# A change to a kernel

A Trainium2 kernel in raw Bass for eight cores. Each change is traced through the code before it is run; then its result is given, and at the end why.

## The inputs

From the reference program:

~~~python
D_MODEL = 2048
BATCH = 1
SEQ = 512
DEPTH = 1
CHUNK = 64
MIX_WIDTH = D_MODEL
HG_HEADS = 8
HG_HEAD_DIM = 128
HG_WIDTH = HG_HEADS * HG_HEAD_DIM
ATT_HEADS = 8
ATT_HEAD_DIM = 128
ATT_WIDTH = ATT_HEADS * ATT_HEAD_DIM
LEFT_CHUNKS = 8
BAND = (LEFT_CHUNKS + 1) * CHUNK
REL_CLIP = 128
D_FF = 5632
CONV_WIDTH = 3
PLE_DIM = 256
EPS = 1e-6
IN_SPLITS = (HG_WIDTH, HG_WIDTH, HG_WIDTH, HG_WIDTH, ATT_WIDTH, ATT_WIDTH, ATT_WIDTH)
IN_COLS = sum(IN_SPLITS)
kernel_name = "hybrid_hgrn2_chunkattn_convffn_ple"
_drawn_inputs = setup_inputs
def setup_inputs(seed: int = 0) -> dict:
    key = jax.random.key(seed)
    ks = jax.random.split(key, 20)
    f32 = jnp.float32
    nrm = lambda k, shape, s: jax.random.normal(k, shape, f32) * s
    return {
        "x": nrm(ks[0], (BATCH, SEQ, D_MODEL), 1.0),
        "p": nrm(ks[1], (DEPTH, BATCH, SEQ, PLE_DIM), 1.0),
        "norm_mix": 1.0 + nrm(ks[2], (DEPTH, D_MODEL), 0.02),
        "w_in": nrm(ks[3], (DEPTH, D_MODEL, IN_COLS), D_MODEL ** -0.5),
        "lb_logits": nrm(ks[4], (DEPTH + 1, HG_WIDTH), 0.5),
        "hg_norm": 1.0 + nrm(ks[5], (DEPTH, HG_HEAD_DIM), 0.02),
        "rel_bias": nrm(ks[6], (DEPTH, ATT_HEADS, 2 * REL_CLIP + 1), 0.5),
        "w_out": nrm(ks[7], (DEPTH, MIX_WIDTH, D_MODEL), MIX_WIDTH ** -0.5),
        "norm_ffn": 1.0 + nrm(ks[8], (DEPTH, D_MODEL), 0.02),
        "w_up": nrm(ks[9], (DEPTH, D_MODEL, 2 * D_FF), D_MODEL ** -0.5),
        "conv_w": nrm(ks[10], (DEPTH, CONV_WIDTH, 2 * D_FF), CONV_WIDTH ** -0.5),
        "conv_b": nrm(ks[11], (DEPTH, 2 * D_FF), 0.02),
        "w_down": nrm(ks[12], (DEPTH, D_FF, D_MODEL), D_FF ** -0.5),
        "norm_ple": 1.0 + nrm(ks[13], (DEPTH, D_MODEL), 0.02),
        "w_ple_gate": nrm(ks[14], (DEPTH, D_MODEL, D_MODEL), D_MODEL ** -0.5),
        "w_ple_proj": nrm(ks[15], (DEPTH, PLE_DIM, D_MODEL), PLE_DIM ** -0.5),
        "final_norm": 1.0 + nrm(ks[16], (D_MODEL,), 0.02),
    }
def setup_inputs(seed=0):
    import zlib
    import numpy as np
    out = dict(_drawn_inputs(seed))
    spreads = {}
    factors = {'norm_mix': 4.549,
     'hg_norm': 5.919,
     'norm_ffn': 12.469,
     'conv_b': 12.382,
     'norm_ple': 200.0,
     'final_norm': 24.528,
     'p': 8.0,
     'w_ple_gate': 8.0,
     'w_ple_proj': 8.0}
    for name, (base, spread) in spreads.items():
        noise = np.random.default_rng([zlib.crc32(name.encode()), seed]).standard_normal(out[name].shape)
        drawn = base * np.exp(spread * noise) if base else spread * noise
        out[name] = __import__('jax').numpy.asarray(drawn.astype(out[name].dtype))
    for name, factor in factors.items():
        out[name] = (out[name] * factor).astype(out[name].dtype)
    return out
~~~

## The kernel

This version passes the check below. Parts that the changes do not touch are left out, as marked.

~~~python
from contextlib import ExitStack
import concourse.bass as bass
from concourse import mybir
F32 = mybir.dt.float32
F32R = mybir.dt.float32r
U32 = mybir.dt.uint32
ALU = mybir.AluOpType
ACT = mybir.ActivationFunctionType
AX = mybir.AxisListType
CORES = 8
P = 128
S = 512
D = 2048
KT = D // P
HEADS = 8
OWN = S // CORES
HALO = 2
T = OWN + HALO
ST = S // P
HIST = S - P
Q0 = P - T
FFT = 5632 // P
PK = 2
EPS = 1e-6
LOWEST = -3.3895314e38
LEVELS = 8
GH = 4
# ... lines 28 to 34 stand in the diff
AHEAD = NHIGH - 1
DC = D // S
UC = FFT // 4
OWN_PARTS = [("AQ", 0), ("AQ", 1), ("OG", 0), ("OG", 1), ("RQ", 0), ("RQ", 1)]
OF = []
_own = [(_kind, _c, _k) for _kind, _c in OWN_PARTS for _k in range(8)]
OF += [("K", _h, _k) for _k in range(2) for _h in range(2)]
for (_kind, _h), _follow in zip([(_kind, _h) for _kind in "KF" for _h in range(HEADS)][2:],
                                [(0, 4), (4, 3)] + [(3, 2), (2, 3), (2, 2)] * 2 + [(3, 2), (4, 0)] + [(0, 0)] * 4):
    for _k in range(2):
        OF.append((_kind, _h, _k))
        OF += [_own.pop(0) for _ in range(_follow[_k])]
assert not _own
for _kind, _count, _halves in [
        ("V", 4, 8),
        ("O", DC, KT // 2),
        ("U", 2 * UC, KT // 2),
        ("D", DC, FFT // 2),
        ("G", DC, KT // 2)]:
    for _c in range(_count):
        OF += [(_kind, _c, _k) for _k in range(_halves)]
        if (_kind, _c) == ("D", 0):
            OF += [("E", _e, _k) for _e in range(DC) for _k in range(PK // 2)]
FIRST, LAST = {}, {}
for _n, (_kind, _c, _) in enumerate(OF):
    FIRST.setdefault((_kind, _c), _n)
    LAST[_kind, _c] = _n
HALVES = len(OF)
WHOLE = {("G", 0, 5), ("G", 1, 5), ("G", 2, 3), ("G", 2, 6), ("G", 3, 4), ("G", 3, 5)}
SPLIT_HALVES = [_n for _n in range(HALVES) if OF[_n] not in WHOLE]
SPLITS = {_n: _i for _i, _n in enumerate(SPLIT_HALVES)}
MIXER = FIRST["O", 0]
def step_after(n, us):
    left = us
    while left > 0:
        n += 1
        left -= 5.2 if OF[n][0] in "KFV" else 1.4
    return n
OWN_TURNS = [(kind, step_after(LAST[kind, c], 1.0), c) for kind, c in OWN_PARTS]
RQ_AT = OWN_PARTS.index(("RQ", 0))
AQ_T = [at for kind, at, _ in OWN_TURNS if kind == "AQ"]
SC_AT, PT_AT = [], []
KEYS_AT = []
for _h in range(HEADS):
    SC_AT.append(max([LAST["K", _h] + 2, AQ_T[_h // GH] + 1] + [x + 2 for x in SC_AT[-1:]]))
    KEYS_AT.append(max([LAST["K", _h] + 1] + [x + 1 for x in SC_AT[_h - 2:_h - 1] if _h >= 2]))
    PT_AT.append(max([step_after(SC_AT[-1], 3.5)] + [x + 1 for x in PT_AT[-1:]]))
LEVEL_AT = [LAST["F", 3] + 2, LAST["F", 7] + 2]
HIST_AT = [LEVEL_AT[0] + LEVELS + 1, LEVEL_AT[1] + LEVELS]
LB_AT = LAST["K", 0] + 10
REC_AT = [LAST["V", 0] + 2, LAST["V", 1] + 2]
ATT_AT = [LAST["V", 2] + 2, LAST["V", 3] + 2]
H_SQUARED = [LAST["O", DC - 1] + 4, LAST["D", DC - 1] + 1]
H_TURN = {}
for _r, _kind in enumerate("OD"):
    for _c in range(DC):
# ... lines 91 to 114 stand in the diff
    return ap.rearrange("p (b two m) -> p b two m", two=2, m=m)[:, :, 1, :]
def build(nc, xT, x_own, gains, w_all, lb_logits, hg_gain, bias_rows, halo_flag, conv, pT, masks, eye,
          gain_rows, outT):
    with ExitStack() as ctx:
        def sem(name):
            return ctx.enter_context(nc.semaphore(name))
        cursor = [(nc.sbuf_base + 63) // 64 * 64]
        def put(name, shape, dt=F32):
            size = 4
            for d in shape[1:]:
                size *= d
            off = cursor[0]
            cursor[0] += (size + 31) // 32 * 32
            return nc.alloc_sbuf_tensor_at(name, shape, dt, offset=off)
        ring, low_ring = [], []
        def put_unit(name):
            at = cursor[0]
            raw_unit = put(name, [P, UW])
            cursor[0] = at
            return raw_unit, put(f"{name}_lo", [P, UW], F32R)
        def add_unit(name):
# ... lines 136 to 141 stand in the diff
        tok_root = put("tok_root", [P, ST + 1])
        tok_rstd = put("tok_rstd", [P, ST + 1])
        gain = put("gain", [P, 4, KT])
        conv_c = put("conv_c", [P, 2 * FFT, 4])
        ones = put("ones", [P, P])
        ident = put("ident", [P, P])
        halo_first = put("halo_first", [P, T])
        lbl = put("lbl", [P, 2, HEADS])
        lb = put("lb", [P, 6, HEADS])
        hgn = put("hgn", [P, 1])
        flag = put("flag", [P, 1])
        eps = put("eps", [P, 1])
        neg_max = put("neg_max", [P, 2])
        row_sum = put("row_sum", [P, 2])
        row_inv = put("row_inv", [P, 2])
        ssq = put("ssq", [P, 3, DC])
        ss = put("ss", [P, 3])
        h_root = put("h_root", [P, 3])
        h_rstd = put("h_rstd", [P, 3])
        window_at = cursor[0]
        rstd = put("rstd", [P, S])
        mask = put("mask", [P, P + (LEVELS - 1) * P // 2])
        window_end, cursor[0] = cursor[0], window_at
        n_hi = put("n_hi", [P, KT, T], F32R)
        assert cursor[0] <= window_end
        cursor[0] = window_at
        gain_row = put("gain_row", [P, D // 2])
        assert cursor[0] <= window_end
        cursor[0] = window_end
        p_own = put("p_own", [P, PK, OWN])
        y_at = cursor[0]
        y = put("y", [P, KT, T])
        y_end, cursor[0] = cursor[0], y_at
        y_lo = put("y_lo", [P, KT, T], F32R)
        cursor[0] = y_at
        f_tmp = put("f_tmp", [P, 4, OWN])
        silu = put("silu", [P, 4, OWN])
        p_hi = put("p_hi", [P, PK, OWN], F32R)
        p_lo = put("p_lo", [P, PK, OWN], F32R)
        assert cursor[0] <= y_end
        cursor[0] = y_end
        score_at = cursor[0]
        sq = [put(f"sq{i}", [P, S]) for i in range(SQUARES)]
        sq_sum = put("sq_sum", [P, S])
        cursor[0] = score_at
        own_tok = [put(f"own_tok{i}", [P, S]) for i in range(2)]
        cursor[0] = score_at
# ... lines 189 to 194 left out
        cursor[0] = head_at
# ... lines 196 to 200 left out
        cursor[0] = score_at
# ... lines 202 to 204 left out
        tap = [[put(f"tap{half}_{i}", [P, 4, OWN]) for i in range(3)] for half in range(2)]
        cursor[0] = tap_at
        n_both = put("n_both", [P, KT, 2 * OWN], F32R)
        h_sq = put("h_sq", [P, S])
        assert cursor[0] <= score_at + 2 * 4 * UW
        cursor[0] = score_at
        spare = [put_unit(f"spare{i}") for i in range(4)]
        after_spare = cursor[0]
        cursor[0] = head_end
# ... lines 214 to 216 left out
        cursor[0] = bias_at
        qg = [put(f"qg{g}", [P, S]) for g in range(2)]
        kg = [put(f"kg{g}", [P, S]) for g in range(2)]
        fg = [put(f"fg{g}", [P, 1024]) for g in range(2)]
        assert cursor[0] <= bias_end and after_spare <= bias_end
        cursor[0] = bias_end
        xs_at = cursor[0]
        xs = put("xs", [P, KT, S])
        xs_end = cursor[0] + 128
        cursor[0] = xs_at
        iv = put("iv", [P, ST, S])
        gate = put("gate", [P, HEADS, T])
        prob_t = put("prob_t", [P, HEADS, ST, T])
        hist_at = cursor[0]
        k_hist = [put(f"k_hist{g}", [P, GH, HIST]) for g in range(2)]
        assert cursor[0] <= xs_end
        cursor[0] = xs_at
        aq = put("aq", [P, HEADS, T])
        cursor[0] = xs_end - 4 * UW
        spare.append(put_unit("spare4"))
        cursor[0] = xs_end - 4 * UW - 4 * KT * T
        assert cursor[0] >= hist_at
        y_hi = put("y_hi", [P, KT, T], F32R)
        cursor[0] -= 4 * KT * T + 4 * UW
        spare.append(put_unit("spare5"))
        cursor[0] = xs_end - 2 * 4 * UW - 4 * KT * T - 4 * S
        first_h_sq = put("first_h_sq", [P, S])
        cursor[0] = after_spare
        n_f = put("n_f", [P, KT, T])
        cursor[0] = after_spare
        n_lo = put("n_lo", [P, KT, T], F32R)
        h_at = cursor[0] = (cursor[0] + 63) // 64 * 64
        h = put("h", [P, D])
        rows_at = cursor[0]
        f_both = put("f_both", [P, FFT, 2 * OWN], F32R)
        assert cursor[0] <= xs_end
        cursor[0] = rows_at
        out_row = [put(f"out_row{c}", [P, S]) for c in range(DC - 1)]
        late_row = put("late_row", [P, D // 2])
# ... lines 256 to 267 stand in the diff
        cursor[0] = a_end
        assert cursor[0] <= nc.sbuf_usable_end, (cursor[0], nc.sbuf_usable_end)
        bank = [ctx.enter_context(nc.psum_tensor(f"bank{i}", [P, S], F32)) for i in range(8)]
        unit_in = [sem(f"unit_in{i}") for i in range(PLACES)]
        piece_in = [sem(f"piece_in{i}") for i in range(4)]
        first_in = [sem(f"first_in{i}") for i in range(2)]
        piece_hi = sem("piece_hi")
        piece_lo = sem("piece_lo")
        last_in_half = [sem(f"last_in_half{i}") for i in range(2)]
        x_in = [sem(f"x_in{i}") for i in range(8)]
        gain_in = sem("gain_in")
        const_in = sem("const_in")
        h_in = sem("h_in")
        row_in = sem("row_in")
        consts = sem("consts")
        nh_ready = sem("nh_ready")
        nl_ready = sem("nl_ready")
        sq_ready = sem("sq_ready")
        sq_added = sem("sq_added")
        ms_done = sem("ms_done")
        root_ready = sem("root_ready")
        rstd_ready = sem("rstd_ready")
        hi_ready = sem("hi_ready")
        lo_ready = sem("lo_ready")
        half_done = sem("half_done")
        tile_read = sem("tile_read")
        own_copied = sem("own_copied")
        own_turned = sem("own_turned")
        own_ready = sem("own_ready")
        dve_steps = sem("dve_steps")
        lb_step = sem("lb_step")
        lb_exp = sem("lb_exp")
        sc_done = sem("sc_done")
        sc_read = sem("sc_read")
        sc_max = sem("sc_max")
        sc_exp = sem("sc_exp")
        sc_prob = sem("sc_prob")
        pt_done = sem("pt_done")
        pt_copied = sem("pt_copied")
# ... lines 307 to 315 left out
        iv_act = sem("iv_act")
        iv_dve = sem("iv_dve")
        mix_done = sem("mix_done")
        hg_og = sem("hg_og")
        hg_sq = sem("hg_sq")
        hg_ms = sem("hg_ms")
        hg_root = sem("hg_root")
        y_ready = sem("y_ready")
        y_att = sem("y_att")
        yh_ready = sem("yh_ready")
        yl_ready = sem("yl_ready")
        h_ready = sem("h_ready")
        h_squared = sem("h_squared")
        h_summed = sem("h_summed")
        h_turned = sem("h_turned")
        h_factored = sem("h_factored")
        order_ready = sem("order_ready")
        h_sorted = sem("h_sorted")
        nf_ready = sem("nf_ready")
        n_high = sem("n_high")
        n_ready = sem("n_ready")
        u_copied = sem("u_copied")
        u_turned = sem("u_turned")
        taps_ready = sem("taps_ready")
        last_tap = sem("last_tap")
        pool_steps = sem("pool_steps")
        conv_ready = sem("conv_ready")
        silu_done = sem("silu_done")
        f_ready = sem("f_ready")
        fh_ready = sem("fh_ready")
        fl_ready = sem("fl_ready")
        ph_ready = sem("ph_ready")
        pl_ready = sem("pl_ready")
        gu_ready = sem("gu_ready")
        gate_summed = sem("gate_summed")
        gs_ready = sem("gs_ready")
        row_moved = sem("row_moved")
        row_applied = sem("row_applied")
# ... lines 354 to 371 stand in the diff
        def tile_bank(t):
            return bank[4 + t if t < 2 else t % 2]
        def row_gain(c):
            return (gain_row, late_row)[c // 2][0:OWN, c % 2 * S:c % 2 * S + S]
        block = ctx.enter_context(nc.Block())
        @block.sync
        def _(sp):
# ... lines 379 to 388 stand in the diff
                load_piece(1, part)
            load_x(2)
            load_x(3)
            load_half(2)
# ... lines 393 to 414 stand in the diff
                sp.dma_start(outT[:, cols], h[0:OWN, cols]).then_inc(stored, 16)
            sp.wait_ge(stored, 16 * DC)
        @block.gpsimd
        def _(pool):
            nc.gpsimd.memset(ones[:], 1.0)
            nc.gpsimd.memset(eps[:], EPS).then_inc(consts, 1)
            for j in range(2 * UC):
                c, half = divmod(j, 2)
                t0, t1, t2 = (tap[half][i][:] for i in range(3))
                pool.wait_ge(taps_ready, j + 1)
                nc.gpsimd.tensor_tensor(t1, t1, t0, ALU.add).then_inc(pool_steps, 1)
                pool.wait_ge(last_tap, j + 1)
                pool.wait_ge(pool_steps, j + 1)
                nc.gpsimd.tensor_tensor(t2, t2, t1, ALU.add).then_inc(conv_ready, 1)
                if half:
                    pool.wait_ge(conv_ready, j + 1)
                    pool.wait_ge(silu_done, c + 1)
                    if c:
                        pool.wait_ge(fl_ready, c)
                    nc.gpsimd.tensor_tensor(f_tmp[:], silu[:], t2, ALU.mult).then_inc(f_ready, 1)
                    pool.wait_ge(fh_ready, c + 1)
                    nc.gpsimd.tensor_tensor(f_both[:, 4 * c:4 * c + 4, OWN:], f_tmp[:],
                                            f_both[:, 4 * c:4 * c + 4, 0:OWN].bitcast(F32), ALU.subtract).then_inc(fl_ready, 1)
            pool.wait_ge(row_in, 16)
            pool.wait_ge(half_done, LAST["D", DC - 1] + 1)
            nc.gpsimd.tensor_copy(late_row[0:OWN, :], gain_row[OWN:2 * OWN, :]).then_inc(row_moved, 1)
            for c in range(DC - 1):
                cols = slice(S * c, S * c + S)
                if c == DC - 2:
                    pool.wait_ge(row_moved, 1)
                pool.wait_ge(h_ready, 2 * DC + c + 1)
                nc.gpsimd.tensor_tensor(out_row[c][0:OWN, :], h[0:OWN, cols], row_gain(c),
                                        ALU.mult).then_inc(row_applied, 1)
        @block.scalar
        def _(act):
            def high(n):
                act.wait_ge(*landed(n))
                if SPLITS[n] >= NHIGH:
                    act.wait_ge(half_done, SPLIT_HALVES[SPLITS[n] - NHIGH] + 1)
                nc.scalar.activation(high_part(n), raw(n), ACT.Copy).then_inc(hi_ready, 1)
            def high_piece(i, part):
                cols = slice(part * HW // 2, (part + 1) * HW // 2)
                act.wait_ge(piece_in[2 * part + i], 16)
                nc.scalar.activation(w_hi[i][:, cols], raw(i)[:, cols], ACT.Copy).then_inc((piece_hi, hi_ready)[part], 1)
# ... lines 459 to 462 left out
            def copy_own(i, kind, c):
                act.wait_ge(half_done, LAST[kind, c] + 1)
# ... lines 465 to 470 left out
            def take_own(i, kind, c):
# ... lines 472 to 475 left out
                elif kind == "RQ":
# ... lines 477 to 531 left out
            def root_h(r, tokens):
                act.wait_ge(h_summed, r + 1)
                nc.scalar.activation(h_root[0:tokens, r:r + 1], ss[0:tokens, r:r + 1], ACT.Sqrt, bias=eps[0:tokens, :],
                                     scale=1.0 / D).then_inc(root_ready, 1)
# ... lines 536 to 540 left out
            def copy_u(j):
                act.wait_ge(half_done, LAST["U", j] + 1)
# ... lines 543 to 548 left out
            def tap_last(j):
# ... lines 550 to 553 left out
                for k in range(4):
                    at = 4 * j + k
                    inst = nc.scalar.activation(tap[half][2][:, k, :], bank[2 + half][:, k * T + HALO:(k + 1) * T],
                                                ACT.Identity, bias=conv_c[:, at, 3:4], scale=conv_c[:, at, 2:3])
# ... lines 558 to 566 left out
            def upper_gate(c):
                act.wait_ge(half_done, LAST["G", c] + 1)
# ... lines 569 to 571 left out
            def sigmoid_gate(c):
# ... lines 573 to 578 left out
                else:
                    act.wait_ge(half_done, HALVES)
# ... lines 581 to 587 left out
            for m in range(KT):
                if m % 2 == 0:
                    act.wait_ge(x_in[m // 2], 16)
                nc.scalar.activation(a_hi[:, m, :], xs[:, m, :], ACT.Copy,
# ... lines 592 to 609 left out
            for m in range(12, KT):
# ... lines 611 to 621 left out
            nc.scalar.activation(root[:], bank[7][:], ACT.Sqrt, bias=eps[:], scale=1.0 / D)
            nc.scalar.activation(tok_root[:, 0:ST], bank[6][:, 0:2 * ST].rearrange("p (j two) -> p j two", two=2)[:, :, 0],
                                 ACT.Sqrt, bias=eps[:], scale=1.0 / D)
            nc.scalar.activation(tok_root[0:T, ST:ST + 1], bank[6][0:T, 2 * ST:2 * ST + 1],
                                 ACT.Sqrt, bias=eps[0:T, :], scale=1.0 / D).then_inc(root_ready, 1)
            for n in range(1, HALVES + 5):
                for c in range(4):
                    if n == LAST["V", c] + 1:
                        copy_values(c)
                for i, (kind, _, c) in enumerate(OWN_TURNS):
# ... lines 632 to 638 left out
                if 6 < n + AHEAD < HALVES and n > 1 and n + AHEAD in SPLITS:
# ... lines 640 to 643 left out
                for i, (kind, at, c) in enumerate(OWN_TURNS):
                    if n == at + 1:
# ... lines 646 to 668 left out
                if n == LAST["U", 2 * UC - 1] + 2:
                    act.wait_ge(half_done, LAST["U", 2 * UC - 1] + 1)
                    act.dma_start(gain_row[:], gain_rows).then_inc(row_in, 16)
                for c in range(DC):
                    if n == LAST["O", c] + 1:
                        square_h(0, c, T)
                    if n == LAST["D", c] + 1:
# ... lines 676 to 679 left out
                for j in range(2 * UC):
                    if n == LAST["U", j] + 1:
                        copy_u(j)
                    if n == LAST["U", j] + 7:
                        tap_last(j)
                    if j % 2 == 0 and n == LAST["U", j] + 11:
                        silu_gate(j // 2)
                    if j % 2 == 1 and n == LAST["U", j] + 12:
                        f_high(j // 2)
                if n == LAST["O", DC - 1] + 2:
                    act.wait_ge(half_done, LAST["O", DC - 1] + 1)
# ... lines 691 to 699 left out
            for c in range(2):
                cols = slice(S * c, S * c + S)
                act.wait_ge(h_factored, 3)
                act.wait_ge(row_applied, c + 1)
                nc.scalar.activation(h[0:OWN, cols], out_row[c][0:OWN, :], ACT.Copy,
                                     scale=h_rstd[0:OWN, 2:3]).then_inc(res_act, 1)
            for i, done in ((1, res_act), (3, res_dve)):
                cols = slice(S * i, S * i + S)
                act.wait_ge(done, 2)
                act.dma_start(outT[:, cols], h[0:OWN, cols]).then_inc(stored, 16)
        @block.vector
        def _(dve):
# ... lines 712 to 717 left out
            def low(n):
                dve.wait_ge(hi_ready, SPLITS[n] + 1)
                nc.vector.tensor_tensor(low_part(n), raw(n), high_part(n).bitcast(F32),
                                        ALU.subtract).then_inc(lo_ready, 1)
            def low_piece(i, part):
                cols = slice(part * HW // 2, (part + 1) * HW // 2)
                dve.wait_ge(*((piece_hi, i + 1) if part == 0 else (hi_ready, i + 1)))
                nc.vector.tensor_tensor(low_part(i)[:, cols], raw(i)[:, cols], w_hi[i][:, cols].bitcast(F32),
                                        ALU.subtract).then_inc((piece_lo, lo_ready)[part], 1)
            def window_low(m):
                dve.wait_ge(nh_ready, m + 1)
                nc.vector.scalar_tensor_tensor(a_lo[:, m, :], xs[:, m, :], gain[:, 0, m:m + 1],
                                               a_hi[:, m, :].bitcast(F32), ALU.mult, ALU.subtract).then_inc(nl_ready, 1)
# ... lines 731 to 747 left out
            def evac_tile(t, dst):
                dve.wait_ge(half_done, (LAST["K", t] if t < HEADS else LAST["F", t - HEADS]) + 1)
# ... lines 750 to 776 left out
            def decays(hd):
                g, at = hd // GH, hd % GH * P
# ... lines 779 to 781 left out
                nc.vector.tensor_scalar(fg[g][:, at:at + P], f_sig[:, HIST:S], rest, low_b, ALU.mult, ALU.add)
                nc.vector.tensor_scalar(kg[g][:, at:at + P], k_sig[:, HIST:S], rest, None, ALU.mult)
# ... lines 784 to 790 left out
            def halves(buf, m):
                return buf[:, 0:S].rearrange("p (b two m) -> p b two m", two=2, m=m)
            def level(g, lvl):
# ... lines 794 to 807 left out
                qv, kv = halves(q, m), halves(k, m)
# ... lines 809 to 821 left out
            def copy_values(c):
                if c:
                    dve.wait_ge(mix_done, c)
                for j in (1, 3):
                    dve.wait_ge(*((iv_done, (ST - 1) * c + j + 1) if j < ST - 1 else (half_done, LAST["V", c] + 1)))
# ... lines 827 to 842 left out
            def y_low(i):
                dve.wait_ge(yh_ready, i + 1)
                cols = slice(GH * i, GH * i + GH)
                nc.vector.tensor_tensor(y_lo[:, cols, :], y[:, cols, :], y_hi[:, cols, :].bitcast(F32),
                                        ALU.subtract).then_inc(yl_ready, 1)
            def add_out(c):
                if c == 0:
                    dve.wait_ge(h_in, 16)
                dve.wait_ge(half_done, LAST["O", c] + 1)
                cols = h[0:T, S * c:S * c + S]
                nc.vector.tensor_tensor(cols, cols, bank[c][0:T, :], ALU.add).then_inc(h_ready, 1)
            def add_down(c):
                dve.wait_ge(half_done, LAST["D", c] + 1)
                cols = h[0:OWN, S * c:S * c + S]
                step(nc.vector.tensor_tensor(cols, cols, bank[4 + c][0:OWN, :], ALU.add))
                settle()
                nc.vector.tensor_tensor(cols, cols, bank[4 + c][OWN:2 * OWN, :], ALU.add).then_inc(h_ready, 1)
# ... lines 860 to 907 left out
            def apply_gate(c):
                dve.wait_ge(gs_ready, c + 1)
                dve.wait_ge(half_done, LAST["E", c] + 1)
# ... lines 911 to 913 left out
                cols = h[0:OWN, S * c:S * c + S]
                nc.vector.tensor_tensor(cols, cols, sig, ALU.add).then_inc(h_ready, 1)
# ... lines 916 to 921 left out
            for m in range(KT):
# ... lines 923 to 938 left out
            for m in range(12, KT):
# ... lines 940 to 946 left out
            for n in range(1, HALVES + 5):
                for c in range(4):
                    if n == LAST["V", c] + 1:
                        copy_values(c)
                for c in range(DC):
                    if n == LAST["O", c] + 1:
                        add_out(c)
                    if n == LAST["D", c] + 1:
# ... lines 955 to 964 left out
                if n == LAST["D", DC - 1] + 1:
                    low(n + AHEAD - 1)
                if 6 < n + AHEAD < HALVES and n > 1 and n != LAST["D", DC - 1] and n + AHEAD in SPLITS:
# ... lines 968 to 994 left out
                for j in range(2 * UC):
                    if n == LAST["U", j] + 6:
# ... lines 997 to 1008 left out
            cols = slice(2 * S, 3 * S)
            dve.wait_ge(row_moved, 1)
            dve.wait_ge(row_applied, 3)
            nc.vector.tensor_scalar(h[0:OWN, cols], out_row[2][0:OWN, :], h_rstd[0:OWN, 2:3], None,
                                    ALU.mult).then_inc(res_dve, 1)
            cols = slice(3 * S, 4 * S)
            nc.vector.scalar_tensor_tensor(h[0:OWN, cols], h[0:OWN, cols], h_rstd[0:OWN, 2:3], row_gain(DC - 1),
                                           ALU.mult, ALU.mult).then_inc(res_dve, 1)
        @block.tensor
        def _(pe):
            def parts(n, kk, width):
                cols = slice(kk * width, (kk + 1) * width)
                return high_part(n)[:, cols], low_part(n)[:, cols]
            def window_tile(n, kind, i, k):
# ... lines 1023 to 1026 left out
                for kk in range(8):
                    kt = 8 * k + kk
                    hi, lo = parts(n, kk, P)
                    nc.tensor.matmul(out, hi, a_hi[:, kt, :], start=kt == 0, stop=False)
                    nc.tensor.matmul(out, hi, a_lo[:, kt, :], start=False, stop=False)
                    mm = nc.tensor.matmul(out, lo, a_hi[:, kt, :], start=False, stop=kt == KT - 1)
                return mm
            def first_tiles(k):
                for kk in range(8):
                    kt = 8 * k + kk
                    pe.wait_ge(nl_ready, kt + 1)
                    for i in range(2):
                        n = 2 * k + i
                        pe.wait_ge(*((piece_lo, i + 1) if kt < 4 else (lo_ready, n + 1)))
                        out = tile_bank(i)[:]
                        hi, lo = parts(n, kk, P)
                        nc.tensor.matmul(out, hi, a_hi[:, kt, :], start=kt == 0, stop=False)
                        nc.tensor.matmul(out, hi, a_lo[:, kt, :], start=False, stop=False)
                        mm = nc.tensor.matmul(out, lo, a_hi[:, kt, :], start=False, stop=kt == KT - 1)
                        if kk == 7:
                            mm.then_inc(half_done, 1)
            def window_values(n, c, k):
                for kk in range(2):
                    kt = 2 * k + kk
                    hi, lo = parts(n, kk, S)
                    for j in range(ST):
                        if kt == 0 and c == 0:
# ... lines 1054 to 1057 left out
                        if kt == 0 and c:
                            pe.wait_ge(iv_act if j % 2 == 0 else iv_dve, 2 * (c - 1) + j // 2 + 1)
                        x_hi, x_lo = a_hi[:, kt, j * P:(j + 1) * P], a_lo[:, kt, j * P:(j + 1) * P]
                        nc.tensor.matmul(bank[j][:], x_hi, hi, start=kt == 0, stop=False)
                        nc.tensor.matmul(bank[j][:], x_lo, hi, start=False, stop=False)
                        mm = nc.tensor.matmul(bank[j][:], x_hi, lo, start=False, stop=kt == KT - 1)
                        if kt == KT - 1 and j < ST - 1:
                            mm.then_inc(iv_done, 1)
                return mm
            def own_columns(n, k, out, x_hi, x_lo, t0, t1, tiles, ready=None):
                for kk in range(2):
                    kt = 2 * k + kk
                    if ready is not None:
                        pe.wait_ge(ready[0], ready[1] + kt // 4 + 1)
                    hi, lo = parts(n, kk, S)
                    nc.tensor.matmul(out, x_hi[:, kt, t0:t1], hi, start=kt == 0, stop=False)
                    nc.tensor.matmul(out, x_lo[:, kt, t0:t1], hi, start=False, stop=False)
                    mm = nc.tensor.matmul(out, x_hi[:, kt, t0:t1], lo, start=False, stop=kt == tiles - 1)
                return mm
            def paired_columns(n, k, out, both, tiles, ready):
                for kk in range(2):
                    kt = 2 * k + kk
                    if ready is not None:
                        pe.wait_ge(ready[0], ready[1] + kt // 4 + 1)
                    hi, lo = parts(n, kk, S)
                    if kt < tiles - 1:
                        nc.tensor.matmul(out[:], both[:, kt, :], hi, start=kt == 0, stop=False)
                    mm = nc.tensor.matmul(out[0:OWN, :], both[:, kt, 0:OWN], lo, start=False, stop=False)
                    if kt == tiles - 1:
                        mm = nc.tensor.matmul(out[:], both[:, kt, :], hi, start=False, stop=True)
                return mm
            def whole_columns(n, i, k):
                for kk in range(2):
                    kt = 2 * k + kk
                    mm = nc.tensor.matmul(bank[4 + i][0:OWN, :], n_f[:, kt, 0:OWN], raw(n)[:, kk * S:(kk + 1) * S],
                                          start=False, stop=kt == KT - 1)
                return mm
            def half_unit(n):
                kind, i, k = OF[n]
                if n in SPLITS:
                    pe.wait_ge(lo_ready, SPLITS[n] + 1)
                else:
                    pe.wait_ge(*landed(n))
                if kind in "KF":
                    mm = window_tile(n, kind, i, k)
                elif kind == "V":
                    mm = window_values(n, i, k)
                elif kind in ("AQ", "RQ", "OG"):
                    s = OWN_PARTS.index((kind, i))
                    if k == 0 and s >= 2:
                        pe.wait_ge(own_copied, s - 1)
                    mm = own_columns(n, k, bank[2 + s % 2][0:T, :], a_hi, a_lo, S - T, S, KT)
                elif kind == "O":
                    if k == 0:
                        pe.wait_ge(iv_dve if i % 2 else iv_act, 6 + i // 2 + 1)
                    mm = own_columns(n, k, bank[i][0:T, :], y_hi, y_lo, 0, T, KT, (yl_ready, 0) if i == 0 else None)
                elif kind == "U":
                    if k == 0:
                        pe.wait_ge(*((u_copied, i - 1) if i >= 2 else (h_ready, i + 1)))
                    mm = own_columns(n, k, bank[i % 2][0:T, :], n_hi, n_lo, 0, T, KT, (n_ready, 0) if i == 0 else None)
                elif kind == "D":
                    mm = paired_columns(n, k, bank[4 + i], f_both, FFT, (fl_ready, 0) if i == 0 else None)
                elif kind == "E":
# ... lines 1121 to 1124 left out
                else:
                    if n not in SPLITS:
                        mm = whole_columns(n, i, k)
                    elif i < DC - 1:
                        mm = paired_columns(n, k, bank[4 + i], n_both, KT, (n_ready, DC) if i == 0 else None)
                    else:
                        mm = own_columns(n, k, bank[4 + i][0:OWN, :], n_both[:, :, 0:OWN], n_both[:, :, OWN:], 0, OWN, KT)
                mm.then_inc(half_done, 1)
            def window_norm():
                pe.wait_ge(sq_added, KT - 1)
                pe.wait_ge(consts, 1)
                nc.tensor.matmul(bank[7][:], ones[:], sq_sum[:], start=True, stop=True)
                for j in range(ST + 1):
                    cols = slice(j * P, (j + 1) * P) if j < ST else slice(S - T, S)
                    mm = nc.tensor.matmul(bank[6][0:cols.stop - cols.start, 2 * j:2 * j + 2], sq_sum[:, cols],
# ... lines 1140 to 1162 left out
            def level(g, lvl):
# ... lines 1164 to 1173 left out
                for c in range(GH):
                    cols = slice(c * P, (c + 1) * P)
                    if lvl == 0:
                        mm = nc.tensor.matmul(dst[:, cols], kg[g][:, cols], qg[g][:, cols], start=True, stop=True)
                    else:
                        m = 2 ** (lvl - 1)
                        out = dst[:, c * P // 2:(c + 1) * P // 2].rearrange("p (b m) -> p b m", m=m)
                        mm = nc.tensor.matmul(out, kg[g][:, cols], odd_blocks(qg[g][:, cols], m), start=True, stop=True)
                mm.then_inc(lvl_done, 1)
            def history(g):
# ... lines 1184 to 1189 left out
                for i in range(GH):
                    for j in range(ST - 1):
                        at = (i % 2 * (ST - 1) + j) * T
                        mm = nc.tensor.matmul(bank[4 + i // 2][:, at:at + T], k_hist[g][:, i, j * P:(j + 1) * P],
# ... lines 1194 to 1224 left out
            def turn_h(r, c):
# ... lines 1226 to 1229 left out
                for k in range(4):
                    kt = 4 * c + k
                    mm = nc.tensor.transpose(bank[4 + c][:, k * tokens:(k + 1) * tokens],
                                             h[0:tokens, kt * P:(kt + 1) * P], ident[0:tokens, 0:tokens])
# ... lines 1234 to 1248 left out
            for n in range(4, HALVES):
# ... lines 1250 to 1256 left out
                for i, (_, at, _) in enumerate(OWN_TURNS):
                    if n == at:
# ... lines 1259 to 1269 left out
                    if n == REC_AT[g]:
                        mix_recurrence(g)
                    if n == REC_AT[g] + 1:
                        sum_o(g)
                    if n == ATT_AT[g]:
                        mix_attention(g)
                for j in range(2 * UC):
                    if n == LAST["U", j] + 4:
                        turn_u(j)
def kernel(x, p, norm_mix, w_in, lb_logits, hg_norm, rel_bias, w_out, norm_ffn,
           w_up, conv_w, conv_b, w_down, norm_ple, w_ple_gate, w_ple_proj, final_norm):
    import numpy as np
    import concourse.bacc as bacc
    from concourse.bass_utils import run_bass_kernel_spmd as run
    f32 = [np.asarray(a) for a in (x, p, norm_mix, w_in, lb_logits, hg_norm, rel_bias, w_out, norm_ffn,
                                   w_up, conv_w, conv_b, w_down, norm_ple, w_ple_gate, w_ple_proj, final_norm)]
    (x, p, norm_mix, w_in, lb_logits, hg_norm, rel_bias, w_out, norm_ffn,
     w_up, conv_w, conv_b, w_down, norm_ple, w_ple_gate, w_ple_proj, final_norm) = f32
    c = np.ascontiguousarray
    WIDTH = HEADS * P
    def tiles(part, hd):
        at = part * WIDTH + hd * P
        return w_in[0][:, at:at + P].reshape(KT, P, P).transpose(1, 0, 2).reshape(P, 2, HW).transpose(1, 0, 2)
    def chunk(w, c):
        return w[:, S * c:S * c + S].reshape(-1, 2, P, S).transpose(0, 2, 1, 3).reshape(-1, P, HW)
    PARTS = {"RQ": 0, "F": 1, "I": 2, "OG": 3, "AQ": 4, "K": 5, "AV": 6}
    halves = []
    segment = {}
    for kind, i, k in OF:
        if k == 0:
            if kind in "KF":
                segment[kind, i] = tiles(PARTS[kind], i)
            elif kind == "V":
                segment[kind, i] = chunk(w_in[0], PARTS["I" if i < 2 else "AV"] * 2 + i % 2)
            elif kind in PARTS:
                segment[kind, i] = chunk(w_in[0], PARTS[kind] * 2 + i)
            elif kind == "U":
                segment[kind, i] = chunk(w_up[0], i % 2 * UC + i // 2)
# ... lines 1308 to 1314 stand in the diff
    lbt = lb_logits.reshape(2, HEADS, P).transpose(2, 0, 1)
    s, t = np.arange(P)[:, None], np.arange(P)[None, :]
    lv = [s == t] + [(s // (2 * m) == t // (2 * m)) & (s // m % 2 == 0) & (t // m % 2 == 1)
                     for m in (1, 2, 4, 8, 16, 32, 64)]
    lv = [lv[0]] + [b.reshape(P, -1, 2, m)[:, :, 1].reshape(P, P // 2)
                    for b, m in zip(lv[1:], (1, 2, 4, 8, 16, 32, 64))]
    masks = np.concatenate(lv, axis=1).astype(np.float32)
    window = np.concatenate([np.arange(HIST)[::-1], np.arange(HIST, S)])
    own_pos = np.arange(S - T, S)
    clip = (rel_bias.shape[2] - 1) // 2
    rel_or_none = np.concatenate([rel_bias[0], np.full((HEADS, 1), LOWEST, np.float32)], axis=1)
    shared = {
        "in_gains": gains, "in_weights": stream, "in_lb": lbt, "in_hgn": hg_norm.reshape(P, 1),
        "in_conv": cv, "in_masks": masks, "in_eye": np.eye(P, dtype=np.float32),
        "in_gain_rows": np.repeat(final_norm.reshape(2, D // 2), OWN, axis=0),
    }
    shared = {n: c(a) for n, a in shared.items()}
    padded = np.concatenate([np.zeros((S, D), np.float32), x[0]], axis=0)
    maps = []
    for core in range(CORES):
        first = OWN * (core + 1) - S
        xw = padded[first + S:first + 2 * S]
        same_or_before = own_pos[:, None] // OWN >= window[None, :] // OWN
        seen = same_or_before & (window[None, :] + first >= 0)
        rel = np.clip(own_pos[:, None] - window[None, :], -clip, clip) + clip
        rel = np.where(seen, rel, 2 * clip + 1)
        own = {
            "in_x": xw[window].reshape(S, KT, P).transpose(2, 1, 0),
            "in_x_own": np.concatenate([xw[own_pos[HALO:]], xw[own_pos[:HALO]]], axis=0),
            "in_bias": rel_or_none[:, rel].transpose(1, 0, 2),
            "in_flag": np.where(np.arange(P)[:, None] >= HALO, 1.0, float(core > 0)).astype(np.float32),
            "in_p": p[0, 0, OWN * core:OWN * (core + 1)].reshape(OWN, PK, P).transpose(2, 1, 0),
        }
        maps.append({**shared, **{n: c(a) for n, a in own.items()}})
    names = ["in_x", "in_x_own", "in_gains", "in_weights", "in_lb", "in_hgn", "in_bias", "in_flag", "in_conv",
             "in_p", "in_masks", "in_eye", "in_gain_rows"]
    nc = bacc.Bacc("TRN2", target_bir_lowering=False, num_devices=1, dynamic_dma_scratch_size=1024)
    args = [nc.dram_tensor(n, maps[0][n].shape, mybir.dt.from_np(maps[0][n].dtype), kind="ExternalInput").ap()
            for n in names]
    out = nc.dram_tensor("out_t", (OWN, D), F32, kind="ExternalOutput").ap()
    build(nc, *args, out)
    r = run(nc, maps, core_ids=list(range(CORES)))
    return c(np.concatenate([r.results[core]["out_t"] for core in range(CORES)], axis=0).reshape(1, S, D))
~~~

## The check

Each version is built for the chip and then run in the instruction-level simulator with its race detector on. The run must end, and the outputs must be finite and agree with the reference within bounds. A version can fail by a data race, a semaphore race, a deadlock, NaN or inf, wrong values, a read of memory that it has not written, or a refusal by the build. The simulator fills memory that was never written with NaN and refuses most reads of bytes that still belong to an earlier tile.

## Change 1, to the kernel above

~~~diff
--- before.py
+++ after.py
@@ -28,7 +28,7 @@
 SQUARES = 6
 EARLY_SQ = {4: 0, 6: 1, 8: 2, 10: 3, 12: 4}
 RING = 7
-QUARTERS = 8
+PAIRS = KT // 2
 UW = 2048
 HW = UW // 2
 NHIGH = 6
@@ -91,24 +91,41 @@
         H_TURN[LAST[_kind, _c] + (3 if _c < DC - 1 else 2)] = (_r, _c)
 assert KEYS_AT == sorted(KEYS_AT) and KEYS_AT[-1] <= LAST["F", 0]
 assert LEVEL_AT[0] + LEVELS <= LEVEL_AT[1] and LEVEL_AT[1] + LEVELS <= REC_AT[0]
-FIRST_FREE = [0] * RING + [FIRST["V", 3] + 2 * (_i // 2) + 2 for _i in range(QUARTERS)]
+FIRST_FREE = [0] * RING + [OF.index(("V", 3, _k)) + 1 for _k in range(PAIRS)]
 FIRST_FREE += [REC_AT[1] + 3] * 2 + [HIST_AT[1] + 2] * 3 + [LAST["V", 3] + 4]
-LAST_HELD = [HALVES] * (RING + QUARTERS) + [LAST["U", 0]] * 2 + [HALVES] * 2 + [LAST["U", 14], LAST["U", 2]]
+LAST_HELD = [HALVES] * (RING + PAIRS) + [LAST["U", 0]] * 2 + [HALVES] * 2 + [LAST["U", 14], LAST["U", 2]]
 PLACES = len(FIRST_FREE)
+TWINS = [_i for _i in range(0, RING - 1, 2)] + [RING + _i for _i in range(0, PAIRS, 2)] + [RING + PAIRS, RING + PAIRS + 2]
+ALONE = [_i for _i in range(PLACES) if _i not in TWINS and _i - 1 not in TWINS]
+TWIN_PART = (FIRST["U", 1] // 2, LAST["D", 2] // 2)
 def place_units():
-    free_after, held = list(FIRST_FREE), [None] * PLACES
-    slot_of, load_of, before = [], [], []
+    free_after, used = list(FIRST_FREE), [False] * PLACES
+    slot_of, transfer_of, transfers = [], [], []
     count = [0] * PLACES
-    for u in range(HALVES // 2):
-        i = min((at, i) for i, at in enumerate(free_after) if LAST_HELD[i] > 2 * u)[1]
-        assert free_after[i] < 2 * u or u < RING
-        slot_of.append(i)
-        before.append(held[i])
-        count[i] += 1
-        load_of.append(count[i])
-        held[i] = u
-        free_after[i] = 2 * u + 2
-    return slot_of, load_of, before
+    u = 0
+    while u < HALVES // 2:
+        choices = [(free_after[i], 1, i) for i in range(PLACES) if LAST_HELD[i] > 2 * u]
+        if TWIN_PART[0] <= u < TWIN_PART[1]:
+            choices = [(at, k, i) for at, k, i in choices if i in ALONE]
+            choices += [(max(free_after[i:i + 2]), 2, i) for i in TWINS if min(LAST_HELD[i:i + 2]) > 2 * u + 2]
+        at, units, i = min(choices)
+        assert at < 2 * u or u < RING
+        if u >= 2:
+            count[i] += 1
+        transfers.append((u, units, i, count[i], at if all(used[i:i + units]) else None))
+        for k in range(units):
+            slot_of.append(i + k)
+            transfer_of.append(len(transfers) - 1)
+            used[i + k] = True
+            free_after[i + k] = 2 * (u + k) + 2
+        u += units
+    return slot_of, transfer_of, transfers
+class Rows:
+    def __init__(self, pairs):
+        self.pairs = pairs
+    def __getitem__(self, at):
+        rows, kt, cols = at
+        return self.pairs[kt // 2][rows, kt % 2, cols]
 def level_offset(m):
     return 1024 - 1024 // m
 def odd_blocks(ap, m):
@@ -136,6 +153,7 @@
             raw_unit, low_unit = put_unit(name)
             ring.append(raw_unit)
             low_ring.append(low_unit)
+        ring_at = cursor[0]
         for i in range(RING):
             add_unit(f"ring{i}")
         w_hi = [put(f"w_hi{i}", [P, HW], F32R) for i in range(NHIGH)]
@@ -256,12 +274,26 @@
         assert cursor[0] <= xs_end
         cursor[0] = xs_end
         a_at = cursor[0]
-        a_hi = put("a_hi", [P, KT, S], F32R)
-        a_lo = put("a_lo", [P, KT, S], F32R)
+        hi_pairs, lo_pairs = [], []
+        for i in range(PAIRS):
+            pair_at = cursor[0]
+            hi_pairs.append(put(f"a_hi{i}", [P, 2, S], F32R))
+            lo_pairs.append(put(f"a_lo{i}", [P, 2, S], F32R))
+            pair_end, cursor[0] = cursor[0], pair_at
+            add_unit(f"ring{RING + i}")
+            assert cursor[0] == pair_end
+        a_hi, a_lo = Rows(hi_pairs), Rows(lo_pairs)
         a_end = cursor[0]
-        for i in range(QUARTERS):
-            cursor[0] = a_at + i % 2 * (a_end - a_at) // 2 + i // 2 * 4 * UW
-            add_unit(f"ring{RING + i}")
+        spare_at = [score_at + i * 4 * UW for i in range(4)]
+        twin_at = {i: ring_at + i * 4 * UW for i in TWINS if i < RING}
+        twin_at.update({RING + i: a_at + i * 4 * UW for i in range(0, PAIRS, 2)})
+        twin_at.update({RING + PAIRS + i: spare_at[i] for i in (0, 2)})
+        after_pairs = cursor[0]
+        twin = {}
+        for i, at in twin_at.items():
+            cursor[0] = at
+            twin[i] = put(f"twin{i}", [P, 2 * UW])
+        cursor[0] = after_pairs
         for raw_unit, low_unit in spare:
             ring.append(raw_unit)
             low_ring.append(low_unit)
@@ -354,18 +386,22 @@
         res_act = sem("res_act")
         res_dve = sem("res_dve")
         stored = sem("stored")
-        slot_of, load_of, before = place_units()
+        slot_of, transfer_of, transfers = place_units()
         def landed(n):
             if 2 <= n < 4:
                 return first_in[n - 2], 16
             if n >= HALVES - 2:
                 return last_in_half[n - HALVES + 2], 16
-            return unit_in[slot_of[n // 2]], 16 * (load_of[n // 2] - (slot_of[n // 2] < 2))
+            _, _, i, count, _ = transfers[transfer_of[n // 2]]
+            return unit_in[i], 16 * count
         def raw(n):
             at = n % 2 * HW
             return ring[slot_of[n // 2]][:, at:at + HW]
         def high_part(n):
             return w_hi[SPLITS[n] % NHIGH][:]
+        def from_stream(u, units):
+            size = P * UW
+            return w_all[u * size:(u + units) * size].rearrange("(p c) -> p c", p=P)
         def low_part(n):
             at = n % 2 * HW
             return low_ring[slot_of[n // 2]][:, at:at + HW]
@@ -379,10 +415,10 @@
             def load_x(i):
                 sp.dma_start(xs[:, 2 * i:2 * i + 2, :], xT[:, 2 * i:2 * i + 2, :]).then_inc(x_in[i], 16)
             def load_half(n):
-                sp.dma_start(raw(n), w_all[n // 2][:, n % 2 * HW:n % 2 * HW + HW]).then_inc(landed(n)[0], 16)
+                sp.dma_start(raw(n), from_stream(n // 2, 1)[:, n % 2 * HW:n % 2 * HW + HW]).then_inc(landed(n)[0], 16)
             def load_piece(i, part):
                 cols = slice(i * HW + part * HW // 2, i * HW + (part + 1) * HW // 2)
-                sp.dma_start(ring[0][:, cols], w_all[0][:, cols]).then_inc(piece_in[2 * part + i], 16)
+                sp.dma_start(ring[0][:, cols], from_stream(0, 1)[:, cols]).then_inc(piece_in[2 * part + i], 16)
             for part in range(2):
                 load_x(part)
                 load_piece(0, part)
@@ -393,22 +429,22 @@
             load_half(3)
             for i in range(4, 8):
                 load_x(i)
-            for u in range(2, HALVES // 2):
-                if before[u] is not None:
-                    sp.wait_ge(half_done, 2 * before[u] + 2)
-                elif slot_of[u] == PLACES - 1:
+            for u, units, i, count, free_after in transfers[2:]:
+                if free_after is not None:
+                    sp.wait_ge(half_done, free_after)
+                elif i == PLACES - 1:
                     sp.wait_ge(y_att, 2)
-                elif slot_of[u] >= RING + QUARTERS + 2:
+                elif i >= RING + PAIRS + 2:
                     sp.wait_ge(hist_done, 2)
-                elif slot_of[u] >= RING + QUARTERS:
+                elif i >= RING + PAIRS:
                     sp.wait_ge(y_ready, 2)
-                elif slot_of[u] >= RING:
-                    sp.wait_ge(half_done, FIRST["V", 3] + 2 * ((slot_of[u] - RING) // 2) + 2)
+                elif i >= RING:
+                    sp.wait_ge(half_done, FIRST_FREE[i])
                 if u == HALVES // 2 - 1:
                     load_half(2 * u)
                     load_half(2 * u + 1)
                 else:
-                    sp.dma_start(ring[slot_of[u]][:], w_all[u]).then_inc(unit_in[slot_of[u]], 16)
+                    sp.dma_start((twin[i] if units == 2 else ring[i])[:], from_stream(u, units)).then_inc(unit_in[i], 16)
             for i, done in ((2, res_dve), (0, res_act)):
                 cols = slice(S * i, S * i + S)
                 sp.wait_ge(done, 1)
@@ -1308,7 +1344,8 @@
             else:
                 segment[kind, i] = chunk({"O": w_out, "D": w_down, "E": w_ple_proj, "G": w_ple_gate}[kind][0], i)
         halves.append(segment[kind, i][k:k + 1])
-    stream = np.concatenate(halves, axis=0).reshape(HALVES // 2, 2, P, HW).transpose(0, 2, 1, 3).reshape(-1, P, UW)
+    units = np.concatenate(halves, axis=0).reshape(HALVES // 2, 2, P, HW).transpose(0, 2, 1, 3).reshape(-1, P, UW)
+    stream = np.concatenate([units[u:u + k].transpose(1, 0, 2).ravel() for u, k, _, _, _ in place_units()[2]])
     up_order = np.array([4 * c + half * FFT + k for c in range(UC) for half in range(2) for k in range(4)])
     cv = np.concatenate([conv_w[0], conv_b], axis=0).reshape(4, 2 * FFT, P)[:, up_order].transpose(2, 1, 0)
     gains = np.concatenate([norm_mix, norm_ffn, norm_ple, final_norm[None]], axis=0).reshape(4, KT, P).transpose(2, 0, 1)
~~~

### Trace

1. The diff, hunk by hunk.
 - `QUARTERS` becomes `PAIRS = KT // 2` = 8.
 - `FIRST_FREE` for places 7..14 changes; `TWINS`, `ALONE` and `TWIN_PART` are new. `place_units` returns `transfers`, and `Rows` is new.
 - `ring_at` is recorded before ring0..6.
 - `a_hi`/`a_lo` become eight interleaved pairs, each sharing 8 KiB with a ring unit; `twin` tensors alias two neighbouring units.
 - `landed` takes the semaphore and count from `transfers`; `from_stream` views a flat `w_all`.
 - `load_half`, `load_piece` and the SP load loop use `from_stream`.
 - The host packs `stream` as one flat array, transfer by transfer.

2. Addresses. One unit is 2048 × 4 = 8192 bytes and the rounding to 32 changes nothing, so ring0..6 are contiguous from `ring_at`. A pair is `[P, 2, S]` high (4096) plus low (4096) = 8192, which `assert cursor[0] == pair_end` checks. Place 7+i covers pair i exactly, and eight pairs take 65536, the old `a_hi` plus `a_lo`. Growth is nil. The spares 0..3 are put in sequence from `score_at`, matching `spare_at`.

3. Twin indices. `range(0, RING - 1, 2)` gives 0, 2, 4; then 7, 9, 11, 13; then 15, 17. PLACES = 7+8+2+3+1 = 21, so `ALONE` is 6, 19, 20. Each twin starts at its first unit's address and covers 16384 bytes, the two units. The `ring` list order is ring0..6, the pair units, then the spares, so the indices agree.

4. `Rows`. Printed uses include `a_hi[:, m, :]`, `a_lo[:, m, :]`, `a_hi[:, kt, j * P:(j + 1) * P]` and `x_hi[:, kt, t0:t1]`, all with an integer middle index. kt = 5 returns pair 2, row 1, a contiguous `[P, S]` row of the same dtype. Writers and readers go through the same object. Some uses may stand in left-out lines (592-609, 923-946); those are not printed.

5. Is a pair dead when its place is loaded? `window_values` of half k reads kt = 2k, 2k+1, which is pair k alone. The own columns are all popped before V (`assert not _own`), and O reads `y_hi`. `FIRST_FREE[7 + k]` = index of ("V", 3, k) + 1, the `half_done` value after that half. The Trainium skill page on TensorE says matmuls complete in program order, so this increment covers the readers. Closed.

6. Can a twin load fall into the `None` branch, where only the first place's `FIRST_FREE` is awaited? Let L = LAST["F", 7]. V3 spans L+25..L+32, O L+33..L+64, U0 L+65..L+72, and U1 starts at L+73. Number units w from V0: w covers halves L+1+2w and L+2+2w and releases its place at L+3+2w. The greedy takes the earliest release. Releases up to L+33: the seven initial places, the units before V, w = 0..15, and 13 new places (three at L+14, two at L+21, eight at L+26..L+33). These serve every unit through w = 35. U1's first unit is w = 36, so every place except 20 (release L+36) has been used when twins begin. Place 20 is alone, and its first use waits `y_att` through `i == PLACES - 1`. No twin meets the `None` branch.

7. Twin 15 needs `min(LAST_HELD) > 2u + 2`, and its limit is LAST["U", 0], before the twin part; it is never chosen. Twin 17 has limit HALVES. The overlays on spares 0 and 1 (`n_both`, `h_sq`) are therefore never met by a twin. Places 19 and 20 still obey `LAST_HELD[i] > 2 * u`, so `f_both` keeps its protection.

8. Counts. u = 0 and u = 1 land through `piece_in` and `first_in`, and `count` starts at u >= 2. u = 7 in place 0 has count 1 and awaits 16, where the old form computed 16 × (2 − 1). u = 2 in place 2 also awaits 16. A twin increments only `unit_in[i]` by 16; both units map through `transfer_of` to that i and count. A later single load in i+1 uses `unit_in[i + 1]` with its own count. The last unit's count is never awaited, since `landed` sends it to `last_in_half`.

9. Could a reload share a semaphore with an unfinished load? After the twin part, a single load in i may wait only for 2u+2, while ACT's wait for unit u+1 on the same `unit_in[i]` is outstanding. The older load must already have posted its full 16, because half 2u consumed it before `half_done` reached 2u+2. Thus increments never mix, and the late wait asks for a value already reached. The Trainium skill page on DMA warns against two DMAs in flight on one semaphore; here only one is.

10. Reuse of bytes. A twin reload waits for `max(free_after[i:i + 2])`, covering both units. Before `half_done` counts a half, PE waited on `lo_ready`, which waited on `hi_ready`, so ACT's raw read, DVE's in-place low write and PE's reads all precede the load. Whole G halves are read by PE itself. A first ring load (places 2..6) needs no wait.

11. Deadlock on SP's queue? `assert at < 2 * u or u < RING` demands that the awaited half precede the unit loaded. With about sixteen twin places, the first wait is near L+35 for a unit at L+73. The first-use waits on `y_ready`, `hist_done` and `y_att` keep their places. There is ample slack.

12. Stream. `units[u:u+2].transpose(1, 0, 2).ravel()` is laid out as partition, unit, column. `from_stream(u, 2)` reads `(p c)` with p = 128 and c = 4096, so the first unit goes to place i and the second to i+1. Offset u × 128 × 2048 holds because transfers are consecutive and cover all units. Units 0, 1 and the last are single (`TWIN_PART` ends in D), so column slices in `load_piece` and `load_half` still give their halves. Each row is a 16 KiB contiguous run, legal on SP.

13. Names: no printed line still uses `QUARTERS`, `before` or `load_of`. The host's `place_units()` repeats the build's result, as it is deterministic.

14. Forecast: nothing found breaks order, bytes or counts. The riskiest access is the twin load over two places, closed by `max(free_after[i:i + 2])` and by all twin places being used before U1. Residual risk lies in left-out uses of `a_hi` and the one-dimensional DRAM view.

Verdict before the run: it passes the check (chance of passing: 88 in 100).

### Result

The version read memory that it had not written, or went out of bounds.

~~~text
RuntimeError: Attempt to read data for sbuf tensor ring4_57 (id: 14) accessed memory that's potentially conflicting with
  - twin4_199 (line 145, 
~~~

## Trying a fix

The message, cut after "line 145,", says that a read through `ring4_57` met bytes which belong to `twin4_199`; line 145 of the failing version is the `nc.alloc_sbuf_tensor_at` in `put`, where the twin was made. In a transfer of two units SP writes `twin[i]`, 16384 bytes from the start of place 4. Afterwards `high` and `low` take `raw(n)`, which still returns a slice of `ring[slot_of[n // 2]]`. The address and the waits are right, but the last writer of those bytes is another tensor, and the check refuses the read. The twin destination in the SP loop sets it off. A repair must read the raw bytes through the tensor that the transfer wrote. `raw` is the one printed place from which ACT, DVE and `whole_columns` get them; `low_part` writes before it is read, so it stays.

~~~diff
--- before.py
+++ after.py
@@ -397,4 +397,8 @@
         def raw(n):
             at = n % 2 * HW
+            _, units, i, _, _ = transfers[transfer_of[n // 2]]
+            if units == 2:
+                at += (slot_of[n // 2] - i) * UW
+                return twin[i][:, at:at + HW]
             return ring[slot_of[n // 2]][:, at:at + HW]
         def high_part(n):
~~~

Writer and reader of every paired unit now name the same tensor. The four halves of a twin lie at columns 0, 1024, 2048 and 3072, so the addresses are those of the ring slices, and single units, pieces and the last unit are read as before. No byte, wait or count changes. What remains is a left-out direct use of `ring`, or a second fault that the refused read hid, since the twin transfers had hardly begun; both look unlikely. Chance of passing: 87 in 100.

The patched version passed the check.

The run confirms that reading a paired unit through `twin[i]` is accepted; the patched version was not run on a chip. The patch only quiets the check: addresses, bytes, waits and counts stay as they were, and no twin transfer or overlap is given up. The forecast's "the twin transfers had hardly begun" is not shown: the refusal dates a read, and SP's loads run ahead of the reads. No other printed place needs mending.

## Why change 1 failed

The rule comes from the checker: for most reads, the read must use the tensor that last wrote the bytes. Before change 1, SP wrote `ring[slot_of[u]][:]` and `raw` read that same tensor. `low_part` needs no change, since `low` writes it under the name that PE reads. By the code's arithmetic a chip would read the same bytes either way; only the checker objects (not run on a chip).

The trace in hindsight. Step 3 found that "Each twin starts at its first unit's address and covers 16384 bytes" and took agreement of addresses for agreement of access. Step 10 ordered the reuse of bytes, and step 13 looked for stale identifiers. None asked under which tensor the data is written and then read, although the check is stated to refuse bytes that still belong to an earlier tile. Step 4 made that very comparison for `a_hi` ("Writers and readers go through the same object") but not for the twins. Step 14's finding on "order, bytes or counts" is not what the result contradicts; its word "closed" for the twin load and the verdict that the version passes rest on this gap. Its "Residual risk lies in left-out uses of `a_hi` and the one-dimensional DRAM view" is wrong too: the fault lay in the printed line of `raw`.

Step 6 has a false number: "three at L+14". `LEVEL_AT[1]` is L+2, `HIST_AT[1]` is L+10 and `FIRST_FREE` adds 2, giving L+12. The count up to L+33 stays 7 + 16 + 13 = 36, so its conclusion holds.

To carry over. When a change makes one DMA fill several buffers through a new tensor laid over them, check that each later read of the loaded data names that tensor, because this checker tracks ownership by tensor even where the addresses are identical.
